# A change to a kernel

A Trainium2 kernel in raw Bass. Each change is traced through the code before it is run; then its result is given, and at the end why.

## The inputs

From the reference program:

~~~python
D_MODEL = 2048
BATCH = 1
SEQ = 512
DEPTH = 1
DEC_BATCH = 8
DEC_SEQ = 8
PAST_LEN = 4096
PAGE_SIZE = 128
D_SSM = D_MODEL // 2
SSM_GROUP_CH = 16
SSM_GROUPS = D_SSM // SSM_GROUP_CH
SSM_STATE = 64
DT_MIN = 1e-3
DT_MAX = 1e-1
D_CONV = D_MODEL // 2
CONV_WIDTH = 3
N_IN = 2 * D_SSM + 4 * D_CONV + 2 * D_MODEL
SPLIT_POINTS = (D_SSM, 2 * D_SSM, 2 * D_SSM + D_CONV, 2 * D_SSM + 2 * D_CONV,
                2 * D_SSM + 3 * D_CONV, 2 * D_SSM + 4 * D_CONV,
                2 * D_SSM + 4 * D_CONV + D_MODEL)
DN_ALPHA = (2 * DEPTH) ** 0.25
DN_BETA = (8 * DEPTH) ** -0.25
LN_EPS = 1e-5
kernel_name = 's5_shortconv_gated_hybrid_step'
_drawn_inputs = setup_inputs
def setup_inputs(seed: int = 0) -> dict:
    key = jax.random.key(seed)
    ks = jax.random.split(key, 24)
    f32 = jnp.float32
    nrm = lambda k, shape, s: jax.random.normal(k, shape, f32) * s
    G, P, GC = SSM_GROUPS, SSM_STATE, SSM_GROUP_CH
    x_prompt = nrm(ks[0], (BATCH, SEQ, D_MODEL), 1.0)
    x_sample = nrm(ks[1], (DEC_BATCH, DEC_SEQ, D_MODEL), 1.0)
    state_ssm_re = nrm(ks[2], (DEPTH, DEC_BATCH, G, P), 0.3)
    state_ssm_im = nrm(ks[3], (DEPTH, DEC_BATCH, G, P), 0.3)
    state_conv = nrm(ks[4], (DEPTH, DEC_BATCH, CONV_WIDTH - 1, D_CONV), 1.0)
    w_in = nrm(ks[5], (DEPTH, D_MODEL, N_IN), D_MODEL ** -0.5)
    ssm_a_re = -0.5 + nrm(ks[6], (DEPTH, G, P), 0.01)
    n_idx = jnp.arange(P, dtype=f32) * math.pi
    ssm_a_im = n_idx + nrm(ks[7], (DEPTH, G, P), 0.01)
    ssm_log_dt = jax.random.uniform(ks[8], (DEPTH, G), f32,
                                    math.log(DT_MIN), math.log(DT_MAX))
    ssm_b_re = nrm(ks[9], (DEPTH, G, P, GC), (2 * GC) ** -0.5)
    ssm_b_im = nrm(ks[10], (DEPTH, G, P, GC), (2 * GC) ** -0.5)
    ssm_c_re = nrm(ks[11], (DEPTH, G, GC, P), P ** -0.5)
    ssm_c_im = nrm(ks[12], (DEPTH, G, GC, P), P ** -0.5)
    ssm_d = nrm(ks[13], (DEPTH, D_SSM), 1.0)
    w_glu = nrm(ks[14], (DEPTH, D_SSM, D_SSM), D_SSM ** -0.5)
    w_out_a = nrm(ks[15], (DEPTH, D_SSM, D_MODEL), DN_BETA * D_SSM ** -0.5)
    conv_w = nrm(ks[16], (DEPTH, CONV_WIDTH, D_CONV), CONV_WIDTH ** -0.5)
    w_out_c = nrm(ks[17], (DEPTH, D_CONV, D_MODEL), DN_BETA * D_CONV ** -0.5)
    w_o = nrm(ks[18], (DEPTH, D_MODEL, D_MODEL), DN_BETA * D_MODEL ** -0.5)
    ln_g = 1.0 + nrm(ks[19], (DEPTH, D_MODEL), 0.01)
    ln_b = nrm(ks[20], (DEPTH, D_MODEL), 0.01)
    return {'x_prompt': x_prompt, 'x_sample': x_sample,
            'state_ssm_re': state_ssm_re, 'state_ssm_im': state_ssm_im,
            'state_conv': state_conv, 'w_in': w_in,
            'ssm_a_re': ssm_a_re, 'ssm_a_im': ssm_a_im, 'ssm_log_dt': ssm_log_dt,
            'ssm_b_re': ssm_b_re, 'ssm_b_im': ssm_b_im,
            'ssm_c_re': ssm_c_re, 'ssm_c_im': ssm_c_im, 'ssm_d': ssm_d,
            'w_glu': w_glu, 'w_out_a': w_out_a, 'conv_w': conv_w,
            'w_out_c': w_out_c, 'w_o': w_o, 'ln_g': ln_g, 'ln_b': ln_b}
def setup_inputs(seed=0):
    import zlib
    import numpy as np
    out = dict(_drawn_inputs(seed))
    spreads = {}
    factors = {'ssm_a_re': 4.312,
     'ssm_c_re': 5.743,
     'ssm_c_im': 5.844,
     'w_glu': 4.853,
     'ln_g': 5.808,
     'ln_b': 5.738}
    for name, (base, spread) in spreads.items():
        noise = np.random.default_rng([zlib.crc32(name.encode()), seed]).standard_normal(out[name].shape)
        drawn = base * np.exp(spread * noise) if base else spread * noise
        out[name] = __import__('jax').numpy.asarray(drawn.astype(out[name].dtype))
    for name, factor in factors.items():
        out[name] = (out[name] * factor).astype(out[name].dtype)
    return out
~~~

## The kernel

This version passes the check below. Parts that the changes do not touch are left out, as marked.

~~~python
import numpy as np
import concourse.bass as bass
import concourse.mybir as mybir
from concourse.alu_op_type import AluOpType as ALU
F32 = mybir.dt.float32
F32R = mybir.dt.float32r
I32 = mybir.dt.int32
ACT = mybir.ActivationFunctionType
P = 128
D_MODEL = 2048
D_SSM = 1024
D_CONV = 1024
SEQ = 512
DEC_B = 8
DEC_T = 8
TOK = SEQ + DEC_B * DEC_T
TH = TOK // 2
KH = 8
KX = D_MODEL // P
NB = 8
GC = 16
STATE = 64
GROUPS = 64
# ... lines 24 to 27 left out
T = 8
# ... lines 29 to 34 stand in the diff
PAD = CH * 2
QPAD = TOK + PAD
CONV_W = 3 + 2 * DEC_B
SETUP = GROUPS + STATE
KROW = (T - 1) * GC + T * GC
# ... lines 40 to 43 left out
H_GLU = H_G + 4 * KX
H_OUTC = H_GLU + NB
H_OUTA = H_OUTC + KX
H_O = H_OUTA + KX
H_END = H_O + 2 * KX
SSM0 = H_CONV
SSM_PER = 16
Y_LOAD = SSM0 + SSM_PER * (BLK - 1) + 23
# ... lines 52 to 56 left out
PI_A = 6.28125
# ... lines 58 to 65 stand in the diff
class Steps:
    def __init__(self, sem):
        self.sem, self.k = sem, 0
    def mark(self, ins):
        ins.then_inc(self.sem, 1)
        self.k += 1
    def value(self):
        return self.k
# ... lines 74 to 101 stand in the diff
        def __init__(self, at):
            self.at = at
        def __call__(self, name, shape, dt=F32):
            t = nc.alloc_sbuf_tensor_at(name, shape, dt, offset=self.at)
            self.at += -(-4 * int(np.prod(shape[1:])) // 32) * 32
# ... lines 107 to 112 stand in the diff
    mb = r("mb", [P, NG, 2, STATE])
# ... lines 114 to 117 left out
    u_raw = r("u_raw", [P, NG, CH])
    uh = r("uh", [P, NG, CH], F32R)
    ul = r("ul", [P, NG, CH], F32R)
    lbh = r("lbh", [P, NG, 2 * STATE], F32R)
    lbl = r("lbl", [P, NG, 2 * STATE], F32R)
    lth = nc.alloc_sbuf_tensor_at("lth", [P, NG, T * GC], F32R, offset=r.at - 2 * 4 * NG * 2 * STATE)
    ltl = nc.alloc_sbuf_tensor_at("ltl", [P, NG, T * GC], F32R, offset=r.at - 4 * NG * 2 * STATE)
    lc = r("lc", [P, NG, 9, GC])
    lch = r("lch", [P, NG, T, GC], F32R)
# ... lines 127 to 133 left out
    y_pre = r("y_pre", [P, NG, CH])
    hh = r("hh", [P, NG, CH], F32R)
    hl = r("hl", [P, NG, CH], F32R)
# ... lines 137 to 146 left out
    st = u_raw
# ... lines 148 to 150 left out
    zeros = r("zeros", [P, 2, KROW - T * GC])
    a_par = r("a_par", [P, 2, SETUP])
    log_dt = r("log_dt", [P, GROUPS + 1])
# ... lines 154 to 156 left out
    tt = [r(f"tt{i}", [P, 8 * GROUPS]) for i in range(2)]
    mq = r("mq", [64, T, 2, STATE])
    assert r.at <= setup_top
    u_stage = out_st
    r = Region(s0)
    yh = r("yh", [P, NB, TOK], F32R)
    yl = r("yl", [P, NB, TOK], F32R)
# ... lines 164 to 184 stand in the diff
    x_in = [r(f"x_in{i}", [P, TOK]) for i in range(2)]
# ... lines 186 to 189 left out
    assert r.at <= r2 + 4 * 8 * TOK
    r = Region(r2 + 4 * KX * TOK)
    mean = r("mean", [P, TOK])
    rstd = r("rstd", [P, TOK])
    mean_r = r("mean_r", [P, TOK])
# ... lines 195 to 197 left out
    y_ps = nc.alloc_psum_tensor("y_ps", [P, 2, 512], F32)
    def halves_of(ps):
        return ps[:, :, 0:TH]
# ... lines 201 to 204 left out
    def by_bank(t):
        return t[:, :, :].rearrange("p (t g) n -> p t (g n)", t=2)
# ... lines 207 to 209 left out
    sz_dram = nc.dram_tensor("sz_dram", [NB, P, TOK], F32, kind="Internal").ap()
# ... lines 211 to 217 stand in the diff
    acc_free = [sem(f"acc_free{i}") for i in range(2)]
# ... lines 219 to 226 left out
    zeros_ready = sem("zeros_ready")
# ... lines 228 to 234 left out
    lb_ready = sem("lb_ready")
    lbh_ready = sem("lbh_ready")
    lbl_ready = sem("lbl_ready")
    lc_ready = sem("lc_ready")
    lch_ready = sem("lch_ready")
# ... lines 240 to 256 left out
    hh_ready = sem("hh_ready")
    hl_ready = sem("hl_ready")
    y_done = sem("y_done")
    y_evac = sem("y_evac")
    y_arg = sem("y_arg")
    y_sig = sem("y_sig")
    y_made = sem("y_made")
    y_stored = sem("y_stored")
# ... lines 265 to 298 left out
    mean_ready = sem("mean_ready")
# ... lines 300 to 312 stand in the diff
    block = nc.Block()
    blk = block.__enter__()
    @blk.sync
    def _(sp):
# ... lines 317 to 325 stand in the diff
                load_half(0)
# ... lines 327 to 333 stand in the diff
        sp.dma_start(h0[:, :, :, :], d["h0"]).then_inc(par_loaded, 16)
        sp.dma_start(conv_par[:, :, :], d["conv_par"]).then_inc(const_loaded, 16)
        sp.dma_start(kmask[:, :], d["kmask"]).then_inc(const_loaded, 16)
        sp.dma_start(ddiag[:, :, :, :], d["ddiag"]).then_inc(const_loaded, 16)
        sp.dma_start(ln_par[:, :, :], d["ln_par"]).then_inc(const_loaded, 16)
        sp.wait_ge(zeros_ready, 1)
        for part in range(2):
            for b in range(BLK):
                sp.dma_start(k_dram[part, b, :, :, 0:KROW - T * GC].rearrange("x p n -> p x n"), zeros[:, :, :]).then_inc(zeros_stored, 16)
# ... lines 343 to 346 left out
        def load_mats(b):
            if b == 0:
                sp.wait_ge(mq_stored, 16 * T)
            else:
                sp.wait_ge(lbl_ready, b)
# ... lines 352 to 356 left out
            sp.dma_start(mb[:, :, :, :].rearrange("p g c s -> p (g c s)"), of_m).then_inc(mats_loaded, 16)
# ... lines 358 to 360 left out
        def load_u(b):
            for s in range(2):
                sp.wait_ge(u_stored[s], 16 * (b + 2 - s) // 2 if b < NB - 1 else 16 * NB // 2)
            if b:
                sp.wait_ge(hl_ready, b)
# ... lines 366 to 371 left out
        def store_k(b):
            sp.wait_ge(kh_ready, b + 1)
            sp.dma_start(k_dram[0, b, :, :, KROW - T * GC:].rearrange("x p n -> p x n"), k_hi[:, :, :].bitcast(F32)).then_inc(k_stored, 16)
            sp.wait_ge(kl_ready, b + 1)
            sp.dma_start(k_dram[1, b, :, :, KROW - T * GC:].rearrange("x p n -> p x n"), k_lo[:, :, :].bitcast(F32)).then_inc(k_stored, 16)
        def load_lt(b):
            sp.wait_ge(k_stored, 32 * (b + 1))
            if b == 0:
                sp.wait_ge(zeros_stored, 16 * 2 * BLK)
            for part, to in enumerate((lth, ltl)):
                src = k_dram[part, b].rearrange("x (q c) n -> c (x q) n", q=4)
                for j in range(T):
                    at = KROW - T * GC - GC * j
                    sp.dma_start(to[GC * j:GC * j + GC, :, :].bitcast(F32), src[0:GC, :, at:at + T * GC]).then_inc(lt_loaded, 16)
        def store_y(b):
            sp.wait_ge(y_made, b + 1)
            dst = y_dram[b].rearrange("(g c) (j k) -> j c g k", c=GC, k=CH)
            for j in range(T):
                sp.dma_start(dst[j], y_pre[GC * j:GC * j + GC, :, :]).then_inc(y_stored, 16)
        def scan_moves(h):
            if (b := ssm_step(h, -1)) is not None:
# ... lines 393 to 415 stand in the diff
                sp.dma_start(u_dram[n], u_stage[s][:, :]).then_inc(u_stored[s], 16)
            if h == H_CONV - 2:
# ... lines 418 to 424 stand in the diff
                sp.wait_ge(yc_ready, n + 1)
# ... lines 426 to 431 left out
                store_out(NB + n, g_sig, n + 1, sg_dram[n])
# ... lines 433 to 438 stand in the diff
                sp.dma_start(y_in[n % 2][:, :], y_dram[n]).then_inc(y_loaded[n % 2], 16)
        store_out(NB + 2 * KX - 1, g_sig, 2 * KX, sg_dram[2 * KX - 1])
# ... lines 441 to 448 left out
        def load_sg(m):
            if m >= 4:
                sp.wait_ge(part_ready, min(m - 3, KX))
                if m - 3 > KX:
                    sp.wait_ge(merged_ready, m - 3 - KX)
# ... lines 454 to 460 left out
        for s in range(4):
            sp.wait_ge(out_stored[s], 16 * (NB + 2 * KX) // 4)
        for n in range(2):
# ... lines 464 to 470 stand in the diff
                load_sz(n + 2)
# ... lines 472 to 485 stand in the diff
                    sp.wait_ge(r_ready, n + 1)
                    sp.dma_start(x_in[n % 2][:, :], d["xT"][n + 2]).then_inc(xin_loaded[n % 2], 16)
        sp.wait_ge(hh_ready, BLK)
# ... lines 489 to 491 left out
        for n in range(KX):
# ... lines 493 to 495 left out
        for s in range(4):
            sp.wait_ge(y_out[s], 16 * KX // 4)
    @blk.tensor
    def _(pe):
        used = [0, 0]
        def fresh(par):
            if used[par]:
                pe.wait_ge(acc_free[par], used[par])
# ... lines 504 to 510 stand in the diff
                wh = w_hi[s][:, k * P:(k + 1) * P]
                wl = w_lo[s][:, k * P:(k + 1) * P]
                for n, (w, m) in enumerate(((wh, mh_), (wh, ml_), (wl, mh_))):
                    for t in range(2):
                        ins = pe.matmul(acc[:, par, t, 0:TH], w, m[:, k0 + k, t * TH:(t + 1) * TH],
                                        start=first and k == 0 and n == 0,
                                        stop=last and k == KH - 1 and n == 2)
            ins.then_inc(half_done, 1)
        def x_there(k):
            pe.wait_ge(xl_ready, k + 1)
        def out_of(ps, g):
            t, at = divmod(g * CH, TH)
            return ps[:, t, at:at + CH]
        def states_in(b):
            pe.wait_ge(lbl_ready, b + 1)
# ... lines 526 to 533 left out
            pe.wait_ge(lc_ready, b + 1)
            if b:
                pe.wait_ge(y_evac, b)
# ... lines 537 to 541 left out
        def outputs(b):
            pe.wait_ge(hl_ready, b + 1)
# ... lines 544 to 546 left out
            for g in range(NG):
# ... lines 548 to 552 left out
                pe.matmul(o, ch, hh[:, g, :], start=False, stop=False)
                pe.matmul(o, ch, hl[:, g, :], start=False, stop=False)
                ins = pe.matmul(o, cl, hh[:, g, :], start=False, stop=True)
            ins.then_inc(y_done, 1)
        for h in range(H_U, H_CONV):
            if h % 4 < 2:
                fresh(h % 2)
# ... lines 560 to 568 stand in the diff
                fresh(par)
            half(h, par, xh, xl, h % 2 * KH, h % 2 == 0, h % 2 == 1)
# ... lines 571 to 590 left out
        for h in range(H_O, H_END):
# ... lines 592 to 594 left out
            if h == H_O + 3:
                pe.wait_ge(ones_ready, 1)
                pe.wait_ge(r_ready, 1)
                sum_features(v_ps, r_all[:, 0, :]).then_inc(pivot_sum, 1)
            half(h, h % 2, mh, ml, (h // 2) % 2 * KH, h % 4 < 2, h % 4 >= 2,
# ... lines 600 to 604 left out
        sum_features(y_ps, acc_q).then_inc(sums_done, 1)
    @blk.scalar
    def _(act):
# ... lines 608 to 617 stand in the diff
        x_high(0)
# ... lines 619 to 638 stand in the diff
                act.activation(by_bank(v_st), halves_of(v_ps), ACT.Copy).then_inc(v_evac, 1)
                act.wait_ge(k_done, b + 1)
                if b:
# ... lines 642 to 648 stand in the diff
                act.activation(k_hi[:, :, :], k_st[:, :, :], ACT.Copy).then_inc(kh_ready, 1)
            if (b := ssm_step(h, 15)) is not None:
                act.wait_ge(st_ready, b + 1)
# ... lines 652 to 667 stand in the diff
            if h == 5:
# ... lines 669 to 673 left out
            if h % 4 >= 2:
                s, n = h % 2, h // 4 * 2 + h % 2
                act.wait_ge(half_done, h + 1)
                if n >= 2:
                    act.wait_ge(u_stored[s], 16 * (n // 2))
                act.activation(two(u_stage[s][:, :]), halves_of(acc[:, s]), ACT.Copy).then_inc(u_evac, 1)
                act.wait_ge(u_evac, n + 1)
# ... lines 681 to 687 stand in the diff
                if n:
                    act.wait_ge(yc_ready, n)
                act.activation(two(conv_c[:, :]), halves_of(acc[:, 0]), ACT.Copy).then_inc(cc_ready, 1)
                act.wait_ge(cc_ready, n + 1)
                act.sem_inc(acc_free[0], 1)
            if l == 5:
                act.wait_ge(q_read, n + 1)
                q = q_pad[:, :].rearrange("p (j k) -> p j k", k=CH)
                act.activation(last_conv[:, n, :, :], q[:, T:T + 2, CP - 1:], ACT.Copy).then_inc(conv_last, 1)
            if l == 7:
                act.wait_ge(half_done, h + 1)
# ... lines 699 to 705 stand in the diff
                if n >= 4:
                    act.wait_ge(out_stored[n % 4], 16 * (n // 4))
                act.activation(two(out_st[n % 4][:, :]), halves_of(acc[:, n % 2]), ACT.Sigmoid).then_inc(za_sig, 1)
            scan_steps(h)
        def y_high(n):
# ... lines 711 to 717 stand in the diff
                act.wait_ge(out_stored[n % 4], 16 * ((n + NB) // 4))
                act.activation(two(out_st[n % 4][:, :]), halves_of(acc[:, n % 2]), ACT.Sigmoid).then_inc(g_sig, 1)
# ... lines 720 to 724 left out
        def gc_high(n):
# ... lines 726 to 732 stand in the diff
            gc_high(n)
            act.wait_ge(half_done, h + 1)
            if n:
                act.wait_ge(ya_ready, n)
            act.activation(two(sig_t[:, :]), halves_of(acc[:, h % 2]), ACT.Sigmoid).then_inc(glu_sig, 1)
# ... lines 738 to 740 left out
            act.activation(gah[:, n, :], y_f[:, :], ACT.Copy).then_inc(gah_ready, 1)
        def merged_high(k):
# ... lines 743 to 749 stand in the diff
                merged_high(h - H_OUTA - 1)
        merged_high(KX - 1)
        def square(n):
# ... lines 753 to 759 stand in the diff
                act.activation(two(pivot[:, :]), halves_of(v_ps), ACT.Copy, scale=1.0 / P).then_inc(pivot_ready, 1)
# ... lines 761 to 764 left out
        act.activation(two(mean[:, :]), halves_of(v_ps), ACT.Copy, scale=1.0 / D_MODEL).then_inc(mean_ready, 1)
# ... lines 766 to 775 stand in the diff
                           bias=ln_par[:, n, 1:2]).then_inc(out_ready, 1)
    @blk.vector
    def _(dve):
        own = Steps(dve_step)
        def link(ins):
            own.mark(ins)
            dve.wait_ge(dve_step, own.value())
        def split(h):
# ... lines 784 to 790 stand in the diff
        def x_low(k):
            dve.wait_ge(xh_ready, k + 1)
            dve.tensor_tensor(xl[:, k, :], x_raw[:, k, :], xh[:, k, :].bitcast(F32), ALU.subtract)\
               .then_inc(xl_ready, 1)
        x_low(0)
# ... lines 796 to 801 stand in the diff
            link(dve.tensor_scalar(s_k[:, 0:n], s_k[:, 0:n], MAGIC, None, ALU.add))
            link(dve.tensor_scalar(s_k[:, 0:n], s_k[:, 0:n], MAGIC, None, ALU.subtract))
# ... lines 804 to 931 left out
        def input_matrix(b):
# ... lines 933 to 938 left out
            dve.tensor_tensor(mb[:, :, 1, :], s[1][:, :, 0, :], s[1][:, :, 1, :], ALU.add).then_inc(lb_ready, 1)
        def output_matrix(b):
# ... lines 941 to 945 left out
            dve.wait_ge(lb_ready, b + 1)
            dve.wait_ge(dve_step, own.value())
            own.mark(dve.tensor_tensor(s[0], cs[0], lam[0], ALU.mult))
            link(dve.tensor_tensor(s[1], cs[1], lam[1], ALU.mult))
            if b:
                dve.wait_ge(lch_ready, b)
# ... lines 952 to 955 left out
            dve.wait_ge(dve_step, own.value())
            own.mark(dve.tensor_tensor(t[0], b_blk[:, 0, :, :], qs[0], ALU.mult))
            link(dve.tensor_tensor(t[1], b_blk[:, 1, :, :], qs[1], ALU.mult))
            dve.tensor_tensor(bbar[:, :, 0:GC], t[0], t[1], ALU.add).then_inc(lc_ready, 1)
        def chunk_sums(b):
# ... lines 961 to 964 left out
            dve.tensor_tensor(k_st[:, :, 0:GC], k_st[:, :, 0:GC], ddiag[:, b, :, :], ALU.add).then_inc(kd_ready, 1)
        def scan(b):
# ... lines 967 to 971 left out
            link(dve.tensor_tensor(s[1].rearrange("p (g n) -> p g n", g=NG),
                                   kmask[:, :].unsqueeze(1).to_broadcast([P, NG, CH]),
                                   mag8[:, b * NG:(b + 1) * NG].unsqueeze(2).to_broadcast([P, NG, CH]), ALU.mult))
            dve.tensor_tensor_scan(flat(v_st), s[1], s[0], 0.0, ALU.mult, ALU.add).then_inc(s_ready, 1)
        def turn_back(b):
            s = [x[:, 0:COLS] for x in scr]
            dve.wait_ge(s_swapped, 32 * (b + 1))
            own.mark(dve.tensor_tensor(s[0], flat(v_st), flat(cos), ALU.mult))
            link(dve.tensor_tensor(s[1], flat(v_sw), flat(sins), ALU.mult))
# ... lines 981 to 1031 stand in the diff
            if h == 2:
                dve.memset(zeros[:, :, :], 0.0).then_inc(zeros_ready, 1)
                dve.wait_ge(par_loaded, 64)
                n = GROUPS + 1
                exp_reduce(log_dt[:, :], n)
                exp_series(n)
# ... lines 1038 to 1072 left out
            if h == 14:
                dve.memset(ones[:, :], 1.0).then_inc(ones_ready, 1)
                dve.wait_ge(zeros_stored, 16 * 2 * BLK)
# ... lines 1076 to 1079 left out
        q = q_pad[:, :].rearrange("p (j k) -> p j k", k=CH)
        for s in range(2):
# ... lines 1082 to 1088 stand in the diff
                if n == 0:
# ... lines 1090 to 1093 left out
                dve.wait_ge(half_done, h + 1)
                own.mark(dve.tensor_copy(q[:, 0:2, CP:], conv_par[:, n, 3:].rearrange("p (t s) -> p t s", t=2)))
                link(dve.tensor_tensor(two(q_pad[:, PAD:]), two(conv_c[:, :]), halves_of(acc[:, 1]), ALU.mult))
# ... lines 1097 to 1106 left out
            if l == 5:
                dve.wait_ge(half_done, h + 1)
                link(dve.tensor_tensor(two(ct[:, :]), two(ct[:, :]), halves_of(acc[:, 0]), ALU.mult))
                free(0)
            if l == 7:
                dve.wait_ge(half_done, h + 1)
                dve.wait_ge(z_sig, n + 1)
                link(dve.tensor_tensor(two(gate_t[:, :]), two(gate_t[:, :]), halves_of(acc[:, 1]), ALU.mult))
                free(1)
# ... lines 1116 to 1122 stand in the diff
                dve.wait_ge(half_done, h + 1)
                dve.wait_ge(za_sig, n + 1)
                dve.tensor_tensor(two(o[:, :]), two(o[:, :]), halves_of(acc[:, n % 2]), ALU.mult)\
                   .then_inc(za_ready, 1)
                dve.wait_ge(za_ready, n + 1)
# ... lines 1128 to 1134 stand in the diff
                dve.wait_ge(yh_ready, n + 1)
# ... lines 1136 to 1142 stand in the diff
               .then_inc(gcl_ready, 1)
# ... lines 1144 to 1153 left out
            dve.tensor_tensor(gal[:, n, :], y_f[:, :], gah[:, n, :].bitcast(F32), ALU.subtract).then_inc(gal_ready, 1)
        def merged_low(k):
            dve.wait_ge(mh_ready, k + 1)
# ... lines 1157 to 1163 stand in the diff
            sg = sg_in[m % 4][:, :]
            if h < H_OUTA:
                dve.tensor_tensor(two(merged[:, m, :]), two(sg), halves_of(acc[:, h % 2]), ALU.mult)\
# ... lines 1167 to 1169 left out
            else:
                n = m - KX
                link(dve.tensor_tensor(two(sg), two(sg), halves_of(acc[:, h % 2]), ALU.mult))
# ... lines 1173 to 1183 left out
        def take_d(n):
            out = r_all[:, n, :]
            dve.tensor_tensor(out, out, pivot[:, :], ALU.subtract).then_inc(d_ready, 1)
# ... lines 1187 to 1191 left out
            if n == KX - 1:
# ... lines 1193 to 1196 left out
# ... lines 1197 to 1203 stand in the diff
                take_d(0)
            if l >= 2:
                n = i * 2 + l - 2
                dve.wait_ge(half_done, h + 1)
# ... lines 1208 to 1212 left out
        link(dve.tensor_scalar(two(rstd[:, :]), halves_of(y_ps), 1.0 / D_MODEL, LN_EPS, ALU.mult, ALU.add))
        dve.wait_ge(mean_ready, 1)
        link(dve.tensor_tensor(mean_r[:, :], mean[:, :], mean[:, :], ALU.mult))
        dve.tensor_tensor(rstd[:, :], rstd[:, :], mean_r[:, :], ALU.subtract).then_inc(var_ready, 1)
        dve.wait_ge(std_ready, 1)
# ... lines 1218 to 1233 stand in the diff
           w_o, ln_g, ln_b):
# ... lines 1235 to 1237 left out
    tokens = np.concatenate([f(x_prompt)[0].reshape(CP, T, D_MODEL), f(x_sample)], 0)
    tokens = tokens.transpose(1, 0, 2).reshape(TOK, D_MODEL)
    xT = np.ascontiguousarray(tokens.T).reshape(KX, P, TOK)
    def halves(w):
        k, n = w.shape
        v = w.reshape(k // (KH * P), KH, P, n // P, P).transpose(3, 0, 2, 1, 4)
# ... lines 1244 to 1262 left out
    def both_ways(re, im):
        own, other = np.concatenate([re, im], 0), np.concatenate([im, re], 0)
        return np.stack([own, other], 1)
    h0 = both_ways(*(f(s)[0].transpose(2, 1, 0) for s in (state_ssm_re, state_ssm_im)))
# ... lines 1267 to 1276 left out
    ddiag = dd.reshape(P, BLK, NG // 4, GC)
    kmask = np.ones(CH, np.float32)
    kmask[0] = 0
    kmask[CP:] = 0
    kmask = np.broadcast_to(kmask, (P, CH))
# ... lines 1282 to 1300 left out
    st = np.asarray(res["out_state"]).reshape(2, STATE, GROUPS, ENDS).transpose(0, 3, 2, 1)
# ... lines 1302 to 1306 left out
~~~

## The check

Each version is built for the chip and then run in the instruction-level simulator with its race detector on. The run must end, and the outputs must be finite and agree with the reference within bounds. A version can fail by a data race, a semaphore race, a deadlock, NaN or inf, wrong values, a read of memory that it has not written, or a refusal by the build. The simulator fills memory that was never written with NaN and refuses most reads of bytes that still belong to an earlier tile.

## Change 1, to the kernel above

~~~diff
--- before.py
+++ after.py
@@ -29,6 +29,7 @@
 CH = TOK // T
 CP = SEQ // T
 NG = 8
+NW = 3
 BLK = GROUPS // NG
 COLS = NG * CH
 ENDS = 1 + DEC_B
@@ -58,8 +59,6 @@
 PI_B = float(np.float32(np.round((TWO_PI - PI_A) * 2.0 ** 20) / 2.0 ** 20))
 PI_C = float(TWO_PI - PI_A - PI_B)
 PI_LESS = 3.1415925
-POOL_BLOCKS = list(range(2, KX - 1, 3))
-DVE_BLOCKS = [n for n in range(KX) if n not in POOL_BLOCKS]
 def ssm_step(h, off):
     b, r = divmod(h - off - SSM0, SSM_PER)
     return b if r == 0 and 0 <= b < BLK else None
@@ -74,28 +73,16 @@
 def build(nc, d):
     sb = lambda name, shape, dt=F32: nc.alloc_sbuf_tensor(name, shape, dt)
     sem = nc.alloc_semaphore
-    w_raw = sb("w_raw", [P, 4, KH * P])
-    w_hi = [sb(f"w_hi{i}", [P, KH * P], F32R) for i in range(2)]
-    w_lo = [sb(f"w_lo{i}", [P, KH * P], F32R) for i in range(2)]
+    w_raw = sb("w_raw", [P, NW, KH * P])
+    w_hi = [sb(f"w_hi{i}", [P, KH * P], F32R) for i in range(NW)]
+    w_lo = [sb(f"w_lo{i}", [P, KH * P], F32R) for i in range(NW)]
     conv_par = sb("conv_par", [P, NB, CONV_W])
     sgn = sb("sgn", [P, 1])
-    kmask = sb("kmask", [P, CH])
-    ddiag = sb("ddiag", [P, BLK, NG // 4, GC])
-    h0 = sb("h0", [P, 2, GROUPS, DEC_B])
-    w0 = sb("w0", [P, GROUPS, DEC_B])
     ones = sb("ones", [P, P])
     sig_table = sb("sig_table", [P, 1])
     ln_par = sb("ln_par", [P, KX, 2])
     last_state = sb("last_state", [P, GROUPS, ENDS])
     last_conv = sb("last_conv", [P, NB, 2, ENDS])
-    q_re1 = sb("q_re1", [P, GROUPS])
-    q_im1 = sb("q_im1", [P, GROUPS])
-    mag8 = sb("mag8", [P, GROUPS])
-    lam_re = sb("lam_re", [P, 9, GROUPS])
-    lam_im = sb("lam_im", [P, 9, GROUPS])
-    fine = sb("fine", [P, 9, 2, GROUPS])
-    coarse = sb("coarse", [P, 9, 2, GROUPS])
-    coarse_s = sb("coarse_s", [P, 9, 2, GROUPS])
     base = nc.sbuf_base + (-nc.sbuf_base) % 32
     end = nc.sbuf_usable_end
     class Region:
@@ -107,6 +94,19 @@
             assert self.at <= end, (name, self.at, end)
             return t
     r = Region(base)
+    kmask = r("kmask", [P, CH])
+    ddiag = r("ddiag", [P, BLK, NG // 4, GC])
+    h0 = r("h0", [P, 2, GROUPS, DEC_B])
+    w0 = r("w0", [P, GROUPS, DEC_B])
+    q_re1 = r("q_re1", [P, GROUPS])
+    q_im1 = r("q_im1", [P, GROUPS])
+    mag8 = r("mag8", [P, GROUPS])
+    lam_re = r("lam_re", [P, 9, GROUPS])
+    lam_im = r("lam_im", [P, 9, GROUPS])
+    fine = r("fine", [P, 9, 2, GROUPS])
+    coarse = r("coarse", [P, 9, 2, GROUPS])
+    coarse_s = r("coarse_s", [P, 9, 2, GROUPS])
+    x0 = r.at
     xh = r("xh", [P, KX, TOK], F32R)
     xl = r("xl", [P, KX, TOK], F32R)
     s0 = r.at
@@ -164,21 +164,22 @@
     y_in = [r(f"y_in{i}", [P, TOK]) for i in range(2)]
     r2 = r.at
     merged = r("merged", [P, KX, TOK])
-    r = Region(base)
+    r = Region(x0)
     gch = r("gch", [P, NB, TOK], F32R)
     gcl = r("gcl", [P, NB, TOK], F32R)
     gah = r("gah", [P, NB, TOK], F32R)
     gal = r("gal", [P, NB, TOK], F32R)
     assert r.at <= s0
-    r = Region(r2 + 4 * KX * TOK)
+    r = Region(base)
     sz_in = [r(f"sz_in{i}", [P, TOK]) for i in range(2)]
     sig_t = r("sig_t", [P, TOK])
     gc_in = [r(f"gc_in{i}", [P, TOK]) for i in range(2)]
     sg_in = gc_in + sz_in
     y_f = y_in[0]
-    mh = nc.alloc_sbuf_tensor_at("mh", [P, KX, TOK], F32R, offset=base)
+    assert r.at <= x0
+    mh = nc.alloc_sbuf_tensor_at("mh", [P, KX, TOK], F32R, offset=x0)
     ml = nc.alloc_sbuf_tensor_at("ml", [P, KX, TOK], F32R, offset=s0)
-    r = Region(base + 4 * KX * TOK)
+    r = Region(x0 + 4 * KX * TOK)
     r_all = r("r_all", [P, KX, TOK])
     assert r.at <= s0
     r = Region(r2)
@@ -211,7 +212,7 @@
     sg_dram = nc.dram_tensor("sg_dram", [2 * KX, P, TOK], F32, kind="Internal").ap()
     mq_dram = nc.dram_tensor("mq_dram", [T, GROUPS, 2 * STATE], F32, kind="Internal").ap()
     k_dram = nc.dram_tensor("k_dram", [2, BLK, 2, P, KROW], F32, kind="Internal").ap()
-    raw_loaded = [sem(f"raw_loaded{i}") for i in range(4)]
+    raw_loaded = [sem(f"raw_loaded{i}") for i in range(NW)]
     hi_ready = sem("hi_ready")
     lo_ready = sem("lo_ready")
     half_done = sem("half_done")
@@ -300,13 +301,11 @@
     var_ready = sem("var_ready")
     std_ready = sem("std_ready")
     rstd_ready = sem("rstd_ready")
-    norm_dve = sem("norm_dve")
-    norm_pool = sem("norm_pool")
+    norm_ready = sem("norm_ready")
     out_ready = sem("out_ready")
     y_out = [sem(f"y_out{i}") for i in range(4)]
     small_stored = sem("small_stored")
     ones_ready = sem("ones_ready")
-    pool_step = sem("pool_step")
     MATS = 16 * 4
     U_LOAD = 16 * T
     LT_LOAD = 16 * T * 2
@@ -317,9 +316,9 @@
         def load_half(h):
             if h >= H_END:
                 return
-            if h >= 4:
-                sp.wait_ge(lo_ready, h - 3)
-            sp.dma_start(w_raw[:, h % 4, :], d["w"][h]).then_inc(raw_loaded[h % 4], 16)
+            if h >= NW:
+                sp.wait_ge(lo_ready, h - NW + 1)
+            sp.dma_start(w_raw[:, h % NW, :], d["w"][h]).then_inc(raw_loaded[h % NW], 16)
         for k in range(4):
             sp.dma_start(x_raw[:, k, :], d["xT"][k]).then_inc(x_loaded[k], 16)
             if k == 0:
@@ -327,7 +326,8 @@
         for k in range(1, 4):
             sp.dma_start(x_raw[:, 4 * k:4 * k + 4, :],
                          d["xT"][4 * k:4 * k + 4].rearrange("k p n -> p k n")).then_inc(x_loaded[3 + k], 16)
-            load_half(k)
+            if k < NW:
+                load_half(k)
         sp.dma_start(log_dt[:, :], d["log_dt"]).then_inc(par_loaded, 16)
         sp.dma_start(a_par[:, :, :], d["a_par"]).then_inc(par_loaded, 16)
         sp.dma_start(sgn[:, :], d["sgn"]).then_inc(par_loaded, 16)
@@ -393,23 +393,23 @@
                 load_mats(b)
             if (b := ssm_step(h, 2)) is not None:
                 load_u(b)
-            if (b := ssm_step(h, 8)) is not None:
+            if (b := ssm_step(h, 9)) is not None:
                 sp.wait_ge(v_ready, b + 1)
                 swap(v_sw, v_st, v_swapped)
-            if (b := ssm_step(h, 10)) is not None:
-                store_k(b)
-            if (b := ssm_step(h, 11)) is not None:
-                load_lt(b)
             if (b := ssm_step(h, 12)) is not None:
                 sp.wait_ge(s_ready, b + 1)
                 swap(v_sw, v_st, s_swapped)
-            if (b := ssm_step(h, 22)) is not None:
+            if (b := ssm_step(h, 11)) is not None:
+                store_k(b)
+            if (b := ssm_step(h, 13)) is not None:
+                load_lt(b)
+            if (b := ssm_step(h, 24)) is not None:
                 store_y(b)
         def store_out(n, ready, count, dst):
             sp.wait_ge(ready, count)
             sp.dma_start(dst, out_st[n % 4][:, :]).then_inc(out_stored[n % 4], 16)
         for h in range(H_U, H_CONV):
-            load_half(h + 4)
+            load_half(h + NW)
             if h % 4 >= 2:
                 s, n = h % 2, h // 4 * 2 + h % 2
                 sp.wait_ge(u_evac, n + 1)
@@ -418,7 +418,7 @@
                 store_mq()
             scan_moves(h)
         for h in range(H_CONV, H_GLU):
-            load_half(h + 4)
+            load_half(h + NW)
             scan_moves(h)
             if H_CONV + 9 <= h < H_ZA + 9 and (h - H_CONV) % 8 == 1:
                 n = (h - H_CONV) // 8 - 1
@@ -433,6 +433,9 @@
             if Y_LOAD <= h < Y_LOAD + NB:
                 n = h - Y_LOAD
                 if n == 0:
+                    sp.wait_ge(y_made, BLK)
+                    sp.wait_ge(y_stored, U_LOAD * (BLK - 1))
+                if n == NB - 1:
                     sp.wait_ge(y_stored, U_LOAD * BLK)
                 if n >= 2:
                     sp.wait_ge(yl_ready, n - 1)
@@ -464,7 +467,7 @@
             load_sz(n)
             load_gc(n)
         for h in range(H_GLU, H_OUTC):
-            load_half(h + 4)
+            load_half(h + NW)
             n = h - H_GLU
             if n + 2 < NB:
                 load_gc(n + 2)
@@ -472,14 +475,14 @@
         for m in range(3):
             load_sg(m)
         for h in range(H_OUTC, H_O):
-            load_half(h + 4)
+            load_half(h + NW)
             if h - H_OUTC + 3 < 2 * KX:
                 load_sg(h - H_OUTC + 3)
         sp.wait_ge(ml_ready, 8)
         for s in range(2):
             sp.dma_start(x_in[s][:, :], d["xT"][s]).then_inc(xin_loaded[s], 16)
         for h in range(H_O, H_END):
-            load_half(h + 4)
+            load_half(h + NW)
             if h % 4 >= 2:
                 n = (h - H_O) // 4 * 2 + h % 2
                 if n + 2 < KX:
@@ -504,7 +507,7 @@
             used[par] += 1
         def half(h, par, mh_, ml_, k0, first, last, per_block=None):
             pe.wait_ge(lo_ready, h + 1)
-            s = h % 2
+            s = h % NW
             for k in range(KH):
                 if per_block is not None:
                     per_block(k0 + k)
@@ -560,9 +563,9 @@
             half(h, h % 2, xh, xl, (h // 2) % 2 * KH, h % 4 < 2, h % 4 >= 2,
                  x_there if h < 4 and h % 2 == 0 else None)
         for h in range(H_CONV, H_GLU):
-            if (b := ssm_step(h, 5)) is not None:
+            if (b := ssm_step(h, 7)) is not None:
                 states_in(b)
-            if (b := ssm_step(h, 17)) is not None:
+            if (b := ssm_step(h, 19)) is not None:
                 outputs(b)
             par = (h // 2) % 2
             if h % 2 == 0:
@@ -608,10 +611,10 @@
         def split(h):
             if h >= H_END:
                 return
-            act.wait_ge(raw_loaded[h % 4], 16 * (h // 4 + 1))
-            if h >= 2:
-                act.wait_ge(half_done, h - 1)
-            act.activation(w_hi[h % 2][:, :], w_raw[:, h % 4, :], ACT.Copy).then_inc(hi_ready, 1)
+            act.wait_ge(raw_loaded[h % NW], 16 * (h // NW + 1))
+            if h >= NW:
+                act.wait_ge(half_done, h - NW + 1)
+            act.activation(w_hi[h % NW][:, :], w_raw[:, h % NW, :], ACT.Copy).then_inc(hi_ready, 1)
         def x_high(k):
             act.wait_ge(x_loaded[k if k < 4 else 3 + k // 4], 16)
             act.activation(xh[:, k, :], x_raw[:, k, :], ACT.Copy).then_inc(xh_ready, 1)
@@ -619,20 +622,21 @@
         split(0)
         for k in range(1, KH):
             x_high(k)
+        split(1)
         def scan_steps(h):
-            if (b := ssm_step(h, 2)) is not None:
+            if (b := ssm_step(h, 3)) is not None:
+                act.wait_ge(lc_ready, b + 1)
+                act.activation(lch[:, :, :, :].rearrange("p g t c -> p g (t c)"),
+                               lc[:, :, 1:, :].rearrange("p g t c -> p g (t c)"), ACT.Copy).then_inc(lch_ready, 1)
+            if (b := ssm_step(h, 4)) is not None:
                 act.wait_ge(lb_ready, b + 1)
                 if b:
                     act.wait_ge(y_done, b)
                 act.activation(lbh[:, :, :], mb[:, :, :, :].rearrange("p g c s -> p g (c s)"), ACT.Copy)\
                    .then_inc(lbh_ready, 1)
-            if (b := ssm_step(h, 3)) is not None:
-                act.wait_ge(lc_ready, b + 1)
-                act.activation(lch[:, :, :, :].rearrange("p g t c -> p g (t c)"),
-                               lc[:, :, 1:, :].rearrange("p g t c -> p g (t c)"), ACT.Copy).then_inc(lch_ready, 1)
                 act.wait_ge(u_loaded, U_LOAD * (b + 1))
                 act.activation(flat(uh), flat(u_raw), ACT.Copy).then_inc(uh_ready, 1)
-            if (b := ssm_step(h, 5)) is not None:
+            if (b := ssm_step(h, 7)) is not None:
                 act.wait_ge(v_done, b + 1)
                 if b:
                     act.wait_ge(st_ready, b)
@@ -642,7 +646,7 @@
                     act.wait_ge(kl_ready, b)
                 act.activation(k_st[:, :, :].rearrange("p h n -> p (h n)"), y_ps[:, 0, 0:2 * P], ACT.Copy)\
                    .then_inc(k_evac, 1)
-            if (b := ssm_step(h, 7)) is not None:
+            if (b := ssm_step(h, 9)) is not None:
                 act.wait_ge(kd_ready, b + 1)
                 if b:
                     act.wait_ge(k_stored, 32 * b)
@@ -652,16 +656,16 @@
                 act.activation(last_state[:, b * NG:(b + 1) * NG, :], st[:, :, CP - 1:], ACT.Copy)
                 act.activation(hh[:, :, 1:CP], st[:, :, 0:CP - 1], ACT.Copy)
                 act.activation(hh[:, :, CP:], h0[:, 0, b * NG:(b + 1) * NG, :], ACT.Copy).then_inc(hh_ready, 1)
-            if (b := ssm_step(h, 17)) is not None:
+            if (b := ssm_step(h, 19)) is not None:
                 act.wait_ge(y_done, b + 1)
                 if b:
                     act.wait_ge(y_stored, U_LOAD * b)
                 act.activation(by_bank(y_pre), halves_of(y_ps), ACT.Copy).then_inc(y_evac, 1)
-            if (b := ssm_step(h, 19)) is not None:
+            if (b := ssm_step(h, 21)) is not None:
                 act.wait_ge(y_arg, b + 1)
                 act.activation(scr[0][:, 0:COLS], scr[0][:, 0:COLS], ACT.Sigmoid, scale=GELU_S).then_inc(y_sig, 1)
         for h in range(H_U, H_CONV):
-            split(h + 1)
+            split(h + 2)
             if h < 2:
                 for k in range(4):
                     x_high(KH + 4 * h + k)
@@ -681,7 +685,7 @@
                 act.sem_inc(acc_free[s], 1)
             scan_steps(h)
         for h in range(H_CONV, H_ZA):
-            split(h + 1)
+            split(h + 2)
             n, l = divmod(h - H_CONV, 8)
             if l == 1:
                 act.wait_ge(half_done, h + 1)
@@ -699,7 +703,7 @@
                 act.activation(two(gate_t[:, :]), halves_of(acc[:, 1]), ACT.Sigmoid).then_inc(z_sig, 1)
             scan_steps(h)
         for h in range(H_ZA, H_G):
-            split(h + 1)
+            split(h + 2)
             if h % 2:
                 n = (h - H_ZA) // 2
                 act.wait_ge(half_done, h + 1)
@@ -711,7 +715,7 @@
             act.wait_ge(y_loaded[n % 2], 16 * (n // 2 + 1))
             act.activation(yh[:, n, :], y_in[n % 2][:, :], ACT.Copy).then_inc(yh_ready, 1)
         for h in range(H_G, H_GLU):
-            split(h + 1)
+            split(h + 2)
             if h % 2:
                 n = (h - H_G) // 2
                 act.wait_ge(half_done, h + 1)
@@ -726,7 +730,7 @@
             act.wait_ge(gc_loaded[n % 2], 16 * (n // 2 + 1))
             act.activation(gch[:, n, :], gc_in[n % 2][:, :], ACT.Copy).then_inc(gch_ready, 1)
         for h in range(H_GLU, H_OUTC):
-            split(h + 1)
+            split(h + 2)
             n = h - H_GLU
             if n == 0:
                 act.wait_ge(half_done, H_GLU)
@@ -743,7 +747,7 @@
             act.wait_ge(merged_ready, k + 1)
             act.activation(mh[:, k, :], merged[:, k, :], ACT.Copy).then_inc(mh_ready, 1)
         for h in range(H_OUTC, H_O):
-            split(h + 1)
+            split(h + 2)
             if h > H_OUTA:
                 if h == H_OUTA + 1:
                     act.wait_ge(half_done, H_OUTA)
@@ -753,7 +757,7 @@
             act.wait_ge(d_ready, n + 1)
             act.activation(sq[n % 2][:, :], r_all[:, n, :], ACT.Square).then_inc(sq_ready, 1)
         for h in range(H_O, H_END):
-            split(h + 1)
+            split(h + 2)
             l, i = (h - H_O) % 4, (h - H_O) // 4
             if h == H_O + 3:
                 act.wait_ge(pivot_sum, 1)
@@ -766,10 +770,7 @@
         act.wait_ge(var_ready, 1)
         act.activation(rstd[:, :], rstd[:, :], ACT.Sqrt).then_inc(std_ready, 1)
         for n in range(KX):
-            if n in POOL_BLOCKS:
-                act.wait_ge(norm_pool, POOL_BLOCKS.index(n) + 1)
-            else:
-                act.wait_ge(norm_dve, DVE_BLOCKS.index(n) + 1)
+            act.wait_ge(norm_ready, n + 1)
             if n >= 4:
                 act.wait_ge(y_out[n % 4], 16 * (n // 4))
             act.activation(o_st[n % 4][:, :], r_all[:, n, :], ACT.Identity, scale=ln_par[:, n, 0:1],
@@ -784,7 +785,7 @@
             if h >= H_END:
                 return
             dve.wait_ge(hi_ready, h + 1)
-            dve.tensor_tensor(w_lo[h % 2][:, :], w_raw[:, h % 4, :], w_hi[h % 2][:, :].bitcast(F32),
+            dve.tensor_tensor(w_lo[h % NW][:, :], w_raw[:, h % NW, :], w_hi[h % NW][:, :].bitcast(F32),
                               ALU.subtract).then_inc(lo_ready, 1)
         def free(par):
             dve.sem_inc(acc_free[par], 1)
@@ -796,6 +797,7 @@
         split(0)
         for k in range(1, KH):
             x_low(k)
+        split(1)
         A_RE, A_IM = a_par[:, 0, :], a_par[:, 1, :]
         def exp_reduce(x, n):
             link(dve.tensor_scalar(s_k[:, 0:n], x, LOG2E, None, ALU.mult))
@@ -981,51 +983,51 @@
             dve.wait_ge(ul_ready, b + 1)
             dve.tensor_tensor(flat(st), s[0], s[1], ALU.subtract).then_inc(st_ready, 1)
         def scan_steps(h):
+            if (b := ssm_step(h, 17)) is not None:
+                dve.wait_ge(hh_ready, b + 1)
+                own.mark(dve.tensor_tensor(hl[:, :, 1:CP], st[:, :, 0:CP - 1], hh[:, :, 1:CP].bitcast(F32), ALU.subtract))
+                dve.tensor_tensor(hl[:, :, CP:], h0[:, 0, b * NG:(b + 1) * NG, :], hh[:, :, CP:].bitcast(F32),
+                                  ALU.subtract).then_inc(hl_ready, 1)
             if (b := ssm_step(h, 0)) is not None:
                 turn_table(b)
             if (b := ssm_step(h, 1)) is not None:
                 input_matrix(b)
             if (b := ssm_step(h, 2)) is not None:
                 output_matrix(b)
-            if (b := ssm_step(h, 3)) is not None:
-                dve.wait_ge(lbh_ready, b + 1)
-                dve.tensor_tensor(lbl[:, :, :], mb[:, :, :, :].rearrange("p g c s -> p g (c s)"),
-                                  lbh[:, :, :].bitcast(F32), ALU.subtract).then_inc(lbl_ready, 1)
             if (b := ssm_step(h, 4)) is not None:
                 dve.wait_ge(lch_ready, b + 1)
                 dve.tensor_tensor(lcl[:, :, :, :].rearrange("p g t c -> p g (t c)"),
                                   lc[:, :, 1:, :].rearrange("p g t c -> p g (t c)"),
                                   lch[:, :, :, :].rearrange("p g t c -> p g (t c)").bitcast(F32),
                                   ALU.subtract).then_inc(lcl_ready, 1)
+            if (b := ssm_step(h, 5)) is not None:
+                dve.wait_ge(lbh_ready, b + 1)
+                dve.tensor_tensor(lbl[:, :, :], mb[:, :, :, :].rearrange("p g c s -> p g (c s)"),
+                                  lbh[:, :, :].bitcast(F32), ALU.subtract).then_inc(lbl_ready, 1)
                 dve.wait_ge(uh_ready, b + 1)
                 dve.tensor_tensor(flat(ul), flat(u_raw), flat(uh).bitcast(F32), ALU.subtract).then_inc(ul_ready, 1)
-            if (b := ssm_step(h, 6)) is not None:
+            if (b := ssm_step(h, 8)) is not None:
                 chunk_sums(b)
-            if (b := ssm_step(h, 8)) is not None:
+            if (b := ssm_step(h, 10)) is not None:
                 dve.wait_ge(kh_ready, b + 1)
                 dve.tensor_tensor(k_lo[:, :, :], k_st[:, :, :], k_hi[:, :, :].bitcast(F32), ALU.subtract)\
                    .then_inc(kl_ready, 1)
-            if (b := ssm_step(h, 10)) is not None:
+            if (b := ssm_step(h, 11)) is not None:
                 scan(b)
             if (b := ssm_step(h, 14)) is not None:
                 turn_back(b)
-            if (b := ssm_step(h, 16)) is not None:
-                dve.wait_ge(hh_ready, b + 1)
-                own.mark(dve.tensor_tensor(hl[:, :, 1:CP], st[:, :, 0:CP - 1], hh[:, :, 1:CP].bitcast(F32), ALU.subtract))
-                dve.tensor_tensor(hl[:, :, CP:], h0[:, 0, b * NG:(b + 1) * NG, :], hh[:, :, CP:].bitcast(F32),
-                                  ALU.subtract).then_inc(hl_ready, 1)
-            if (b := ssm_step(h, 18)) is not None:
+            if (b := ssm_step(h, 20)) is not None:
                 dve.wait_ge(y_evac, b + 1)
                 dve.wait_ge(lc_ready, min(b + 2, BLK))
                 s, y = scr[0][:, 0:COLS], flat(y_pre)
                 link(dve.scalar_tensor_tensor(s, y, GELU_C, y, ALU.mult, ALU.mult))
                 dve.scalar_tensor_tensor(s, s, 1.0, y, ALU.add, ALU.mult).then_inc(y_arg, 1)
-            if (b := ssm_step(h, 20)) is not None:
+            if (b := ssm_step(h, 22)) is not None:
                 dve.wait_ge(y_sig, b + 1)
                 s, y = scr[0][:, 0:COLS], flat(y_pre)
                 dve.tensor_tensor(y, y, s, ALU.mult).then_inc(y_made, 1)
         for h in range(H_U, H_CONV):
-            split(h + 1)
+            split(h + 2)
             if h < 2:
                 for k in range(4):
                     x_low(KH + 4 * h + k)
@@ -1082,7 +1084,7 @@
             dve.wait_ge(u_stored[s], 16 * NB // 2)
         link(dve.memset(q[:, 0:2, 0:1], 0.0))
         for h in range(H_CONV, H_ZA):
-            split(h + 1)
+            split(h + 2)
             n, l = divmod(h - H_CONV, 8)
             ct = conv_t[n % 2]
             if l == 3:
@@ -1116,7 +1118,7 @@
                 dve.tensor_tensor(ct[:, :], ct[:, :], gate_t[:, :], ALU.mult).then_inc(yc_ready, 1)
             scan_steps(h)
         for h in range(H_ZA, H_G):
-            split(h + 1)
+            split(h + 2)
             if h % 2:
                 n = (h - H_ZA) // 2
                 o = out_st[n % 4]
@@ -1128,7 +1130,7 @@
                 free(n % 2)
             scan_steps(h)
         for h in range(H_G, H_GLU):
-            split(h + 1)
+            split(h + 2)
             scan_steps(h)
             if Y_LOAD < h <= Y_LOAD + NB:
                 n = h - Y_LOAD - 1
@@ -1136,7 +1138,7 @@
                 dve.tensor_tensor(yl[:, n, :], y_in[n % 2][:, :], yh[:, n, :].bitcast(F32), ALU.subtract)\
                    .then_inc(yl_ready, 1)
         for h in range(H_GLU, H_OUTC):
-            split(h + 1)
+            split(h + 2)
             n = h - H_GLU
             dve.wait_ge(gch_ready, n + 1)
             dve.tensor_tensor(gcl[:, n, :], gc_in[n % 2][:, :], gch[:, n, :].bitcast(F32), ALU.subtract)\
@@ -1157,7 +1159,7 @@
             dve.tensor_tensor(ml[:, k, :], merged[:, k, :], mh[:, k, :].bitcast(F32), ALU.subtract)\
                .then_inc(ml_ready, 1)
         for h in range(H_OUTC, H_O):
-            split(h + 1)
+            split(h + 2)
             m = h - H_OUTC
             dve.wait_ge(half_done, h + 1)
             dve.wait_ge(sg_loaded[m % 4], 16 * (m // 4 + 1))
@@ -1197,7 +1199,7 @@
             else:
                 link(dve.tensor_tensor(acc_q[:, :], acc_q[:, :], sq[n % 2][:, :], ALU.add))
         for h in range(H_O, H_END):
-            split(h + 1)
+            split(h + 2)
             l, i = (h - H_O) % 4, (h - H_O) // 4
             if h == H_O + 3:
                 dve.wait_ge(pivot_ready, 1)
@@ -1218,16 +1220,9 @@
         link(dve.reciprocal(rstd[:, :], rstd[:, :]))
         dve.tensor_tensor(mean_r[:, :], mean[:, :], rstd[:, :], ALU.mult).then_inc(rstd_ready, 1)
         dve.wait_ge(rstd_ready, 1)
-        for n in DVE_BLOCKS:
+        for n in range(KX):
             link(dve.tensor_tensor(r_all[:, n, :], r_all[:, n, :], rstd[:, :], ALU.mult))
-            dve.tensor_tensor(r_all[:, n, :], r_all[:, n, :], mean_r[:, :], ALU.subtract).then_inc(norm_dve, 1)
-    @blk.gpsimd
-    def _(pool):
-        pool.wait_ge(rstd_ready, 1)
-        for i, n in enumerate(POOL_BLOCKS):
-            pool.tensor_tensor(r_all[:, n, :], r_all[:, n, :], rstd[:, :], ALU.mult).then_inc(pool_step, 1)
-            pool.wait_ge(pool_step, i + 1)
-            pool.tensor_tensor(r_all[:, n, :], r_all[:, n, :], mean_r[:, :], ALU.subtract).then_inc(norm_pool, 1)
+            dve.tensor_tensor(r_all[:, n, :], r_all[:, n, :], mean_r[:, :], ALU.subtract).then_inc(norm_ready, 1)
     block.__exit__(None, None, None)
 def kernel(x_prompt, x_sample, state_ssm_re, state_ssm_im, state_conv, w_in, ssm_a_re, ssm_a_im,
            ssm_log_dt, ssm_b_re, ssm_b_im, ssm_c_re, ssm_c_im, ssm_d, w_glu, w_out_a, conv_w, w_out_c,
~~~

### Trace

1. Hunks in diff order.
- `NW = 3` is added; `POOL_BLOCKS` and `DVE_BLOCKS` go.
- `w_raw` goes from 4 slots to 3; `w_hi` and `w_lo` go from 2 buffers to 3. Twelve constants (`kmask` ... `coarse_s`) move into the region at `base`, and `x0` follows them.
- `gch`, `mh`, `r_all` start from `x0`; `sz_in`, `sig_t`, `gc_in` move to `base`.
- `raw_loaded` has `NW` members; `norm_dve`, `norm_pool`, `pool_step` become `norm_ready`.
- SP: `load_half` uses modulus 3 and waits `lo_ready` for `h - NW + 1`; the preload is limited by `if k < NW`; the loops call `load_half(h + NW)`; scan moves shift steps; the first `y_in` loads wait for `y_made` and part of `y_stored`.
- PE: slot `h % NW`; steps 5 and 17 become 7 and 19.
- ACT and DVE: `split` uses modulus 3, there is an extra `split(1)`, and the loops call `split(h + 2)`; scan steps shift.
- The normalisation runs on DVE alone and the Pool block goes.

2. Region sizes. The moved constants take, per partition, 288 + 1024 + 4096 + 2048 + 3·256 + 2·2304 + 3·4608 = 26656 bytes. The five buffers at `base` need 5·2304 = 11520, so `assert r.at <= x0` holds. The weight buffers change by -4096 + 4096 + 4096 = +4096 bytes, and the moved constants cancel for the first region. The full total against `end` needs left-out lines and cannot be formed.

3. Weight slots. Is a `w_raw` slot overwritten while it is still read? `load_half(h)` waits for `lo_ready` h - 2, which is the subtract of half h - 3, the slot's former occupant. That subtract waited for `hi_ready`, so ACT had also finished reading. `raw_loaded[h % NW]` is awaited at `16 * (h // NW + 1)`: h = 3 gives 32 and h = 5 gives 32, the second fill of each slot. ACT's wait for `half_done` at `h - NW + 1` covers PE's use of `w_hi` and `w_lo` of half h - 3, and DVE's write of `w_lo` follows `hi_ready`. Slot reuse is ordered.

4. Start-up order. How far can each queue get before SP's loop begins? SP issues `load_half(0)` in the first k loop. Then, for k = 1, 2, 3, `if k < NW: load_half(k)` issues halves 1 and 2 only; half 3 was also issued there before the change. SP then queues the parameter loads and stops at `sp.wait_ge(zeros_ready, 1)`. Half 3 is now issued by `load_half(h + NW)` with h = 0 in `for h in range(H_U, H_CONV)`, which stands after that wait on the same queue. `H_U` sits in left-out lines, but `split(0)` ahead of the loop, `if h < 2` and `x_there if h < 4` fit only 0.

5. Who raises `zeros_ready`? The printed producer is `dve.memset(zeros[:, :, :], 0.0).then_inc(zeros_ready, 1)`, under `if h == 2:` in DVE's first loop. DVE must pass iterations 0, 1 and the head of 2 first:
- before the loop: `split(0)` and `split(1)`;
- h = 0: `split(2)`, whose raw half is preloaded;
- h = 1: `split(3)`, which does `dve.wait_ge(hi_ready, 4)`;
- h = 2: `split(4)`, then the memset.

6. Can `hi_ready` reach 4? Its fourth increment is ACT's `split(3)` at ACT's h = 1. That does `act.wait_ge(raw_loaded[0], 16 * (3 // 3 + 1))`, a wait for 32. `raw_loaded[0]` holds 16 from half 0, and the other 16 come from `load_half(3)`. ACT stays there, `hi_ready` stays at 3, and DVE stays in `split(3)` at h = 1.

7. Could another line break the ring? SP waits for `zeros_ready`; DVE must pass `split(3)` to raise it; DVE waits for ACT; ACT waits for `load_half(3)`; that load is behind SP's wait. PE only supplies `half_done`: ACT's `split(3)` wants `half_done` 1, and half 0 needs the first `lo_ready` and `xl_ready`, which DVE gives earlier, so PE is not in the ring. The waiting happens on the issuing sequencer; the Trainium skill's DMA page says DMA engines themselves do not wait on semaphores, so a blocked SP queue cannot issue the later load. The printed lines from the preload to the wait contain no other `load_half`. In the old version DVE's h = 2 called `split(3)`, whose half was preloaded, so the ring did not exist.

8. Scan step shifts, briefly. `lch` at 3, `lcl` at 4, `lbh` and `uh` at ACT 4, `lbl` and `ul` at DVE 5, `states_in` at 7, `chunk_sums` at 8, `k_hi` at 9, `k_lo` at 10, `store_k` at 11, `load_lt` at 13, `outputs` at 19: producers stand at or before consumers. `hl` at step 17 reads `st` at the head of `scan_steps`; for block b this is step 1 of block b + 1, ahead of that trip's `input_matrix`, and `load_u` waits for `hl_ready`.

9. The `y_in` loads. At h = 151 SP waits for `y_made` 8, raised at DVE's h = 150, and for `y_stored` 128·7 = 896. `store_y(7)` is issued at 16 + 112 + 24 = 152, so at 151 the count comes from blocks 0 to 6 alone. `y_dram[7]` is loaded at 158 after 1024. Whether `y_in` or `yl` overlies `y_pre` depends on left-out offsets.

10. Normalisation. DVE links each product before the subtract, and ACT waits for `norm_ready` at n + 1, in the order DVE raises it. This closes.

11. Weighing. The unformed space total and the `y_pre` placement are open but show no fault. The ring of steps 4 to 7 has no dependence on timing: every schedule stops with SP on `zeros_ready`, DVE on `hi_ready` 4 and ACT on `raw_loaded[0]` 32. It is met a few halves into the run, before any output. The forecast is a deadlock.

Verdict before the run: it deadlocks (chance of passing: 3 in 100).

### Result

The version deadlocked.

~~~text
DeadlockException: Deadlock detected!
simulate(): machine quiescent with 52 timeline(s) still parked — deadlock:
  core 0 I-13685: parked on SemWait { wait: SyncWait { sync_type: semaphore, id: 100, ant_name: Some("raw_loaded0"), wait_mode: sem_ge_imm, wait_value: Some(32), wait_reg: None }, receive_overhead_ns: 4 }
  core 0 I-15103: parked on SemWait { wait: SyncWait { sync_type: semaphore, id: 103, ant_name: Some("hi_ready"), wait_mode: sem_ge_imm, wait_value: Some(4), wait_reg: None }, receive_overhead_ns: 7 }
  core 0 I-1530: parked on SemWait { wait: SyncWait { sync_type: semaphore, id: 116, ant_name: Some("xl_ready"), wait_mode: sem_ge_imm, wait_value: Some(13), wait_reg: None }, receive_overhead_ns: 29 }
[cut]
~~~

## Trying a fix

Step 6 found this fault. ACT's `split(3)` wants `raw_loaded0` 32, DVE's wants `hi_ready` 4, and PE stands at `xl_ready` 13, from DVE's h = 1; the rest is cut. Half 4 has the same slip: DVE's `split(4)` precedes the memset. Separately, `lch` at ACT step 3 likely lost its `y_done` order.

~~~diff
--- before.py
+++ after.py
@@ -337,4 +337,6 @@
         sp.dma_start(ddiag[:, :, :, :], d["ddiag"]).then_inc(const_loaded, 16)
         sp.dma_start(ln_par[:, :, :], d["ln_par"]).then_inc(const_loaded, 16)
+        for h in range(NW, NW + 2):
+            load_half(h)
         sp.wait_ge(zeros_ready, 1)
         for part in range(2):
@@ -410,5 +412,6 @@
             sp.dma_start(dst, out_st[n % 4][:, :]).then_inc(out_stored[n % 4], 16)
         for h in range(H_U, H_CONV):
-            load_half(h + NW)
+            if h >= 2:
+                load_half(h + NW)
             if h % 4 >= 2:
                 s, n = h % 2, h // 4 * 2 + h % 2
@@ -627,4 +630,6 @@
             if (b := ssm_step(h, 3)) is not None:
                 act.wait_ge(lc_ready, b + 1)
+                if b:
+                    act.wait_ge(y_done, b)
                 act.activation(lch[:, :, :, :].rearrange("p g t c -> p g (t c)"),
                                lc[:, :, 1:, :].rearrange("p g t c -> p g (t c)"), ACT.Copy).then_inc(lch_ready, 1)
~~~

Halves 3 and 4 are issued before SP waits for `zeros_ready`; they need only `lo_ready` 1 and 2, raised before DVE's loop, and the guard loads neither twice. The added `y_done` wait repeats one that ACT meets later in the same `scan_steps` call; only the `lch` copy stands between the two, and `outputs` of the previous block does not need that copy, so it closes no ring. The remaining risks are faults beyond the start-up: the placement of `y_pre` against `y_in` and `yl`, and orders among the shifted scan steps in left-out lines. Chance of passing: 77 in 100.

The patched version passed the check.

The run confirms that issuing halves 3 and 4 before the wait ends the deadlock; the patched version was not run on a chip. The fault is cured and the three weight slots stay. The added `y_done` wait rests on a guess that `ch`, bound in left-out lines, is `lch`; no run tested it alone. It gives up starting that copy before `outputs` ends. The memset is another place to mend, if `zeros` shares no bytes with data still in use.

## Why change 1 failed

The rule comes from the code: each queue holds later work behind its wait. The Trainium skill's DMA page has the wait sit on the issuing sequencer, so a chip would hang too.

The earlier kernel preloaded four halves and ran `split(h + 1)`, so the `split` ahead of the memset found its half already issued.

The trace in hindsight. The forecast was right. Steps 4 to 7 decided it and hold; the printed part of the message shows the waits of ACT, DVE and PE, and SP's wait for `zeros_ready` is read from the code.

Step 8 is incomplete: apart from `st`, it checks only that "producers stand at or before consumers", not overwrites. In the failing version `lch` at step 3 precedes the `y_done` wait, now at step 4, while `outputs` of the previous block runs at 19, the same h. A race on `lch` is likely but not shown: `ch` is bound in left-out lines, and no run reached this point without the wait. The patched version adds that wait before `lch`. Steps 2 and 9 left the space total and the `y_pre` placement to left-out lines; the patched version leaves both as they were and passes.

To carry over. When a split is moved further ahead or the preload shrinks, follow the first loads of the DMA queue past any wait standing before its loop, and check that the engine raising that semaphore needs, before it raises it, directly or through another engine, no half queued behind that wait.
